# A change to a kernel

A Trainium2 kernel in raw Bass. Each change is traced through the code before it is run; then its result is given, and at the end why.

## The inputs

From the reference program:

~~~python
D_MODEL = 1024
BATCH = 1
SEQ = 1024
DEPTH = 1
LRU_WIDTH = 5 * D_MODEL // 4
LRU_BLOCKS = 16
LRU_BLOCK = LRU_WIDTH // LRU_BLOCKS
CONV_WIDTH = 4
LRU_C = 8.0
RW_HEAD = 64
RW_WIDTH = D_MODEL
RW_HEADS = RW_WIDTH // RW_HEAD
RW_DECAY_LORA = 64
RW_AAA_LORA = 64
RW_MV_LORA = 32
RW_GATE_LORA = 160
RW_LN_EPS = 64e-5
ATT_HEAD = 64
ATT_HEADS = D_MODEL // ATT_HEAD
ATT_KV_HEADS = ATT_HEADS // 4
ATT_GROUP = ATT_HEADS // ATT_KV_HEADS
ATT_WIDTH = ATT_HEADS * ATT_HEAD
KV_WIDTH = ATT_KV_HEADS * ATT_HEAD
WINDOW = 128
BLOCK = 128
D_FF = -(-8 * D_MODEL // (3 * 256)) * 256
N_BRANCH = 3
RMS_EPS = 1e-6
QK_EPS = 1e-6
NEG_INF = -1e30
RW_SIZES = (RW_WIDTH, RW_WIDTH, RW_WIDTH, RW_DECAY_LORA, RW_AAA_LORA, RW_GATE_LORA)
RW_COLS = sum(RW_SIZES)
RW_POINTS = tuple(int(v) for v in np.cumsum(RW_SIZES)[:-1])
IN_SIZES = (LRU_WIDTH, LRU_WIDTH, RW_COLS, ATT_WIDTH, KV_WIDTH, KV_WIDTH, N_BRANCH * D_MODEL)
IN_COLS = sum(IN_SIZES)
~~~

The reference program's inputs, by name, type and shape:

~~~text
x: float32 [1, 1024, 1024]
c: float32 [1, 1024]
w_ada: float32 [1, 1024, 6144]
b_ada: float32 [1, 6144]
w_in: float32 [1, 1024, 10528]
conv_w: float32 [1, 4, 1280]
conv_b: float32 [1, 1280]
lru_wa: float32 [1, 16, 80, 80]
lru_ba: float32 [1, 1280]
lru_wx: float32 [1, 16, 80, 80]
lru_bx: float32 [1, 1280]
lru_lambda: float32 [1, 1280]
w_lru_o: float32 [1, 1280, 1024]
rw_mu: float32 [1, 3360]
rw_w0: float32 [1, 1024]
rw_w2: float32 [1, 64, 1024]
rw_a0: float32 [1, 1024]
rw_a2: float32 [1, 64, 1024]
rw_g2: float32 [1, 160, 1024]
rw_kk: float32 [1, 1024]
rw_ka: float32 [1, 1024]
rw_rk: float32 [1, 1024]
rw_ln_w: float32 [1, 1024]
rw_ln_b: float32 [1, 1024]
rw_v0: float32 [0, 1024]
rw_v1: float32 [0, 1024, 32]
rw_v2: float32 [0, 32, 1024]
w_rw_o: float32 [1, 1024, 1024]
q_gain: float32 [1, 64]
k_gain: float32 [1, 64]
sinks: float32 [1, 16]
w_att_o: float32 [1, 1024, 1024]
w_out: float32 [1, 1024, 1024]
w_ffn_in: float32 [1, 1024, 5632]
w_ffn_out: float32 [1, 2816, 1024]
~~~

## The kernel

This version passes the check below. Parts that the changes do not touch are left out, as marked.

~~~python
import math
from contextlib import ExitStack
import numpy as np
import concourse.bass as bass
from concourse import mybir
F32 = mybir.dt.float32
F32R = mybir.dt.float32r
I32 = mybir.dt.int32
ALU = mybir.AluOpType
ACT = mybir.ActivationFunctionType
AX = mybir.AxisListType
P = 128
T = 1024
D = 1024
KT = D // P
LRU_W, LRU_BLK = 1280, 80
LRU_T = LRU_W // P
LRU_G = 5
RW_W, RW_H = 1024, 64
PAIRS = RW_W // P
KV_HEADS, HEAD = 4, 64
FF = 2816
FF_GROUP = 2
CHUNK = 64
# ... lines 25 to 54 left out
def constants():
# ... lines 56 to 69 left out
    for lv in range(LEVELS):
        s = 2 ** lv
        at = C_LV + 2 * lv * CHUNK
# ... lines 73 to 87 left out
class Block:
    def __init__(self, name, c, i=0):
        at = BASE[name] + c
        self.slot = at % 2
        self.before = i * PER[name] + at
        self.loads = i * (PER[name] // 2) + at // 2 - STREAM_START // 2
def build(nc, a, out):
    ctx = ExitStack()
    with ctx:
# ... lines 97 to 102 left out
        y_a, y_b, y_c, gates = dram("y_a", LRU_W), dram("y_b", RW_W), dram("y_c", D), dram("gates_sig", 3 * D)
        x_hi = sb("x_hi", [P, KT, T], F32R)
        x_lo = sb("x_lo", [P, KT, T], F32R)
        w_raw = sb("w_raw", [P, 2, 1024])
        w_hi = sb("w_hi", [P, 2, 1024], F32R)
        w_lo = sb("w_lo", [P, 2, 1024], F32R)
# ... lines 109 to 115 left out
        ARENA = 25472
        arena = sb("arena", [P, ARENA])
        ps = ctx.enter_context(nc.psum_tensor("ps", [P, 8, 512], F32))
        ident = keep[:, C_ID:C_ID + P]
        headsum = keep[:, C_BD:C_BD + P]
        ones = keep[:, C_ONE:C_ONE + P]
        def carve(sizes):
            at, got = 0, {}
            for name, n in sizes:
                got[name] = arena[:, at:at + n]
                at += n
            assert at <= ARENA, at
            return got
        def pair_of(slot):
            return ps[:, 2 * slot:2 * slot + 2, :]
        def halves(ap):
            return ap.rearrange("p (h n) -> p h n", h=2)
# ... lines 133 to 136 left out
        s_wsplit = sem("weights_split")
        s_dense = sem("dense_done")
        s_yb, s_gst, s_ya = (sem(n) for n in ("y_b_stored", "gate_stored", "y_a_stored"))
        s_yc = [sem(f"y_c_stored_{t}") for t in range(2)]
        stream_sems = [s_dense, s_whi, s_wsplit]
        engine_sems = {"pe": [s_dense], "act": [s_yb, s_gst, s_ya, *s_yc], "dve": [], "pool": [s_whi, s_wsplit]}
        def made_by(engine, *names):
            got = [sem(n) for n in names]
            engine_sems[engine] += got
            return got if len(got) > 1 else got[0]
# ... lines 147 to 160 left out
        def upto(n):
            return max(n, 0) + 1 if isinstance(n, int) else n + 1
# ... lines 163 to 179 left out
        def three_passes(dst, w, x, first, last):
            (wh, wl), (xh, xl) = w, x
            n = len(dst)
            for m, (wp, xp) in enumerate(((wh, xh), (wh, xl), (wl, xh))):
                for h in range(n):
                    ins = nc.tensor.matmul(dst[h], wp, xp[h], start=first and m == 0, stop=last and m == 2)
            return ins
        def dense(pe, blk, width=P, tiles=KT, first=0, ready=None):
            pe.wait_ge(s_wsplit, upto(blk.before + 1))
            dst = [ps[0:width, 2 * blk.slot + h, :] for h in range(2)]
            for k in range(tiles):
                if ready is not None:
                    made, before, steps = ready
                    pe.wait_ge(made, upto(before + (k + 1) * steps))
                w = [t[:, blk.slot, k * width:(k + 1) * width] for t in (w_hi, w_lo)]
                x = [[t[:, first + k, h * 512:(h + 1) * 512] for h in range(2)] for t in (x_hi, x_lo)]
                ins = three_passes(dst, w, x, k == 0, k == tiles - 1)
            ins.then_inc(s_dense, 1)
# ... lines 198 to 208 left out
        sinks_b = small[:, 16:32]
        gains = small[:, 32:34]
# ... lines 211 to 247 left out
        HEADS = (slice(0, 64), slice(64, 128))
# ... lines 249 to 277 left out
        LRU_ARENA = 14 * T + 8 + 20 * P + 2048 + 4 * P
        halo = lr["halo"].rearrange("p (s n) -> p s n", s=2)
        HALO_DONE = (1, 3, 5, 7, 8)
        l_halo = made_by("act", "lru_halo_ready")
        ada_w1 = lr["ada"].rearrange("p (s k m) -> p s k m", s=2, k=KT)
# ... lines 283 to 286 left out
        ADA_PHASE = 4
        ADA_G = (LRU_G - 1) * ADA_PHASE
        s_adb = [sem(f"later_ada_weights_loaded_{k}") for k in range(2)]
        l_ev, l_sa, l_rt, l_exp = made_by("act", "lru_block_evacuated", "lru_gates_ready", "lru_root_ready", "lru_decay_ready")
        l_pe, l_ada = made_by("pe", "lru_gates_done", "ada_sums_taken")
        l_cv, l_sq, l_u, l_out, l_z, gw_zero = made_by(
# ... lines 293 to 317 stand in the diff
        gtl = mg["gt"].rearrange("p (s n) -> p s n", s=2)
        mt = mg["t"].rearrange("p (s n) -> p s n", s=2)
        s_y = [sem("y_tile_loaded_0"), sem("y_tile_loaded_1")]
        s_g = [sem("gate_tile_loaded_0"), sem("gate_tile_loaded_1")]
        s_x2, s_out = [sem("x_loaded_again_0"), sem("x_loaded_again_1")], sem("out_stored")
        m_hi, m_sq, m_rt, m_sil, m_hh, m_o = made_by("act", "operand_high", "x2_squared", "x2_root", "silu_ready", "hidden_high", "out_copied")
        m_lo, m_ev, m_xt, m_res, m_n, m_nh, m_act, m_hl, m_dn = made_by(
            "dve", "operand_low", "merge_steps", "xT_ready", "residual_ready", "x2_rstd", "h2_steps", "hidden_ready", "hidden_low", "down_added")
        m_pe, m_ss, m_dd, m_op = made_by("pe", "xT_done", "x2_sums_done", "down_done", "out_transposed")
        BR = [("oa0", 4, "w_lru_o", 0, y_a, None), ("oa1", 3, "w_lru_o", 512, y_a, None), ("oa2", 3, "w_lru_o", 896, y_a, 0),
              ("oc0", 4, "w_att_o", 0, y_c, None), ("oc1", 4, "w_att_o", 512, y_c, 2),
              ("ob0", 4, "w_rw_o", 0, y_b, None), ("ob1", 4, "w_rw_o", 512, y_b, 1)]
        PARTS = (slice(0, 2), slice(2, 4))
        HALF = KT // 2
# ... lines 332 to 338 stand in the diff
            _n += 8 * M_EV[nm]
        EV_ALL = _n
        def first_step(n):
            nm = BR[n // 8][0]
            return EV0[nm] + n % 8 * M_EV[nm] + 1
        lam_s = made_by("dve", "lambda_steps")
        bias_t = sb("bias_t", [P, 4])
        eps_qk, eps_rms, eps_ln, one_b = bias_t[:, 0:1], bias_t[:, 0:1], bias_t[:, 1:2], bias_t[:, 2:3]
        lsc = sb("lsc", [P, 32])
        SOFT = 5 + 16 + 5 + 3
        PREP = ("L", "mid", "df", "ff", "Lc", "before", "kk", "gain", "k", "b", "rk", "al", "rt", "bt", "kt")
        VC = len(PREP)
        POST = 10
        VZ = 2
        STEPS = CHUNKS - 2
        N_Y1, N_XU = 2 * (LEVELS - 1), 4 * (LEVELS - 2) + 2
# ... lines 355 to 362 stand in the diff
            return i * N_Y1 + (lv - 1) * 2 + B + 1
        def xu_count(i, lv, B, o):
            return i * N_XU + ((lv - 1) * 4 + 2 * B + o if lv < LEVELS - 1 else (lv - 1) * 4 + B) + 1
        blockctx = ctx.enter_context(nc.Block())
        @blockctx.sync
        def _(sp):
# ... lines 369 to 381 left out
            sp.wait_ge(h_lo, upto(KT))
# ... lines 383 to 400 left out
            with sp.Fori(0, TURNS["lru"]) as g:
                for c, (kind, j) in enumerate(LRU_ORDER):
# ... lines 403 to 412 left out
                    if c in (4, 6, 8, 9):
                        first = ADA_PHASE * (4, 6, 8, 9).index(c)
# ... lines 415 to 520 left out
        def _(pe):
            mm = nc.tensor.matmul
# ... lines 523 to 552 left out
            def sums(dst_bank, lhs, x):
                for h in range(2):
                    ins = mm(ps[:, dst_bank + h, :], lhs, x[:, h * 512:(h + 1) * 512], start=True, stop=True)
                return ins
# ... lines 557 to 706 left out
            def lru_gates(g, j):
                pe.wait_ge(l_cv, upto(g * (4 * LRU_G) + 4 * min(j + 2, LRU_G)))
                pe.wait_ge(l_sa, upto(g * (2 * LRU_G) + 2 * j))
# ... lines 710 to 715 left out
                for q in range(2):
                    for h in range(2):
                        hs = slice(h * 512, (h + 1) * 512)
                        mm(ps[:, 4 + 2 * q + h, :], gw[:, j, q, 0, :], xa_t[:, j, hs], start=True, stop=False)
                        ins = mm(ps[:, 4 + 2 * q + h, :], gw[rows, j, q, 1, :], halo[rows, j % 2, hs], start=False, stop=True)
                ins.then_inc(l_pe, 1)
            with pe.Fori(0, TURNS["lru"]) as g:
                for c, (kind, j) in enumerate(LRU_ORDER):
                    pe.wait_ge(l_ev, upto(g * len(LRU_ORDER) + max(c - 1, 0)))
                    if c == 1:
                        pe.wait_ge(a_gate, upto(PAIRS * 3))
                    if kind == "y" and j > 0:
                        pe.wait_ge(ada_acc, upto(g * ADA_G + (ADA0 + ADA_PHASE * j)))
                        pe.wait_ge(l_sa, upto(g * (2 * LRU_G) + 2 * j))
                        for q in range(ADA_PHASE):
                            ins = mm(ps[:, 4, q:q + 1], ada_acc1[:, q, :], ones[:, 0:1], start=True, stop=True)
                        ins.then_inc(l_ada, 1)
# ... lines 733 to 807 stand in the diff
                        n = g * 8 + i * 2 + c
                        if n >= 2:
                            pe.wait_ge(m_ev, upto(first_step(n - 2)))
                        dense(pe, Block(nm, c, i), tiles=kts, first=HALF * (g % 2), ready=(m_lo, Y0[g], 1))
            for t in range(8):
# ... lines 813 to 815 left out
                for k in range(KT):
                    ins = pe.transpose(ps[:, 4 + 2 * (t % 2) + k // 4, (k % 4) * P:(k % 4 + 1) * P], yraw[:, t % 2, k * P:(k + 1) * P], ident)
                ins.then_inc(m_pe, 1)
            for half in range(2):
                first = (HALF * (len(BR) % 2) + HALF * half) % KT
# ... lines 821 to 836 left out
            def down(name, c0, i, turn):
                pe.wait_ge(m_hl, upto(turn * 2 + 2))
                for m in range(8):
# ... lines 840 to 847 left out
                    for k in range(FF_GROUP):
                        at = k * 512 + (m % 4) * P
# ... lines 850 to 868 left out
        def _(act):
# ... lines 870 to 903 left out
            with act.Fori(0, PAIRS) as i:
# ... lines 905 to 956 left out
                act.dma_start(y_b[bass.ds(i * P, P), :], rw["t2"]).then_inc(s_yb, 16)
            act.wait_ge(s_yb, upto(PAIRS * 16))
            with act.Fori(0, TURNS["lru"]) as g:
                for c, (kind, j) in enumerate(LRU_ORDER):
                    blk = Block("lru", c, g)
                    lp = lambda row: lru_par[:, bass.ds(g * LRU_G + (row + j), 1)]
                    if kind == "x":
                        act.wait_ge(s_dense, upto(blk.before + 1))
                        act.wait_ge(l_cv, upto(g * (4 * LRU_G) + 4 * j))
                        act.wait_ge(l_z, upto(1))
                        fn(halves(lr["xp"][:, 3:T + 3]), pair_of(blk.slot), ACT.Copy).then_inc(l_ev, 1)
# ... lines 968 to 970 left out
                    if j + 1 < LRU_G:
                        fn(halo[0:64, j % 2, :], xa_t[0:64, j + 1, :], ACT.Copy).then_inc(l_halo, 1)
                    if j > 0:
                        fn(halo[64:128, j % 2, :], xa_t[64:128, j - 1, :], ACT.Copy).then_inc(l_halo, 1)
                    act.wait_ge(s_dense, upto(blk.before + 1))
                    act.wait_ge(l_out, upto(g * LRU_G + j))
                    fn(halves(lr["gy"]), pair_of(blk.slot), ACT.Gelu_apprx_tanh).then_inc(l_ev, 1)
                    act.wait_ge(l_pe, upto(g * LRU_G + (j + 1)))
                    fn(halves(lr["ga"]), ps[:, 4:6, :], ACT.Sigmoid, bias=lp(LP_BA)).then_inc(l_sa, 1)
                    fn(halves(lr["gx"]), ps[:, 6:8, :], ACT.Sigmoid, bias=lp(LP_BX)).then_inc(l_sa, 1)
                    act.wait_ge(l_sa, upto(g * (2 * LRU_G) + (2 * j + 2)))
                    fn(lr["a2"], lr["ga"], ACT.Exp, scale=rate2[:, bass.ds(g * LRU_G + j, 1)]).then_inc(l_exp, 1)
                    fn(lr["aa"], lr["ga"], ACT.Exp, scale=rate[:, bass.ds(g * LRU_G + j, 1)]).then_inc(l_exp, 1)
                    act.wait_ge(l_sq, upto(g * LRU_G + (j + 1)))
# ... lines 985 to 1057 stand in the diff
            for m in range(KT):
                at = (HALF * (len(BR) % 2) + m) % KT
                if m == 0:
                    act.wait_ge(s_dense, upto(Block("ob1", 0).before))
                if m == HALF:
                    act.wait_ge(s_dense, upto(Block("wout0", 0).before))
                act.wait_ge(m_ev, upto(EV0["ob1"] + 3 * (m + 1)))
                fn(x_hi[:, at, :], mix[:, m, :], ACT.Copy).then_inc(m_hi, 1)
            act.wait_ge(m_ev, upto(EV_ALL))
            for t in range(8):
                act.wait_ge(m_pe, upto(t + 1))
                fn(x2[:, :, t * P:(t + 1) * P], ps[:, 4 + 2 * (t % 2):6 + 2 * (t % 2), :].rearrange("p b (k n) -> p (b k) n", n=P), ACT.Copy).then_inc(m_xt, 1)
            for k in range(KT):
                act.wait_ge(m_res, upto(KT + k + 1))
                if k >= 2:
                    act.wait_ge(m_ss, upto(k - 1))
                fn(mt[:, k % 2, :], x2[:, k, :], ACT.Square).then_inc(m_sq, 1)
            act.wait_ge(m_ss, upto(KT))
            fn(halves(yraw[:, 0, :]), ps[:, 4:6, :], ACT.Sqrt, scale=1.0 / D, bias=eps_rms).then_inc(m_rt, 1)
            for k in range(KT):
                act.wait_ge(m_nh, upto(2 * k + 1))
                fn(x_hi[:, k, :], mt[:, k % 2, :], ACT.Identity, bias=mod[:, MOD_SH2 + k:MOD_SH2 + k + 1]).then_inc(m_hi, 1)
            def hidden(blk, tile, t):
                act.wait_ge(s_dense, upto(blk.before + 1))
                act.wait_ge(m_act, upto(tile))
                fn(halves(gtl[:, 0, :]), pair_of(blk.slot), ACT.Silu).then_inc(m_sil, 1)
            def hidden_high(tile, t):
                act.wait_ge(m_act, upto(tile + 1))
                fn(hid_hi[:, t, :], mt[:, t, :], ACT.Copy).then_inc(m_hh, 1)
# ... lines 1087 to 1100 left out
        def _(dve):
# ... lines 1102 to 1104 left out
            def step(ins):
# ... lines 1106 to 1202 left out
            with dve.Fori(0, PAIRS) as i:
# ... lines 1204 to 1213 left out
                t1, t2, A, L, sig, bn, kt = (rw[n] for n in ("t1", "t2", "A", "L", "sig", "bn", "kt"))
# ... lines 1215 to 1223 left out
                prep("before", v.tensor_tensor(sig, L, sig, ALU.subtract))
                mixed(1, kt)
                prep("kk", v.tensor_scalar(t1, kt, par(PR_KK), None, ALU.mult))
# ... lines 1227 to 1230 left out
                prep("rk", v.scalar_tensor_tensor(rw["y1"], rt, par(PR_RK), kt, ALU.mult, ALU.mult))
# ... lines 1232 to 1344 left out
            def recur(g, j):
                dve.wait_ge(l_exp, upto(g * (2 * LRU_G) + (2 * j + 1)))
                v.tensor_scalar(a2, a2, 1.0, None, ALU.min).then_inc(l_sq, 1)
                dve.wait_ge(l_sa, upto(g * (2 * LRU_G) + (2 * j + 2)))
# ... lines 1349 to 1355 left out
                v.tensor_tensor_scan(gx, aa, gx, 0.0, ALU.mult, ALU.add).then_inc(l_u, 1)
                dve.wait_ge(l_u, upto(g * (3 * LRU_G) + (3 * j + 3)))
                dve.wait_ge(l_ev, upto(g * len(LRU_ORDER) + (LRU_AT["y", j] + 1)))
# ... lines 1359 to 1369 left out
                    if j + 1 < LRU_G:
                        later_ada(g, j)
                    recur(g, j)
            dve.wait_ge(l_out, upto(LRU_T))
# ... lines 1374 to 1452 stand in the diff
                dve.wait_ge(s_yc[t], upto(GROUPS * 16))
            gated = 0
            def split_y(g, part):
                if g < len(BR):
                    for k in range(BR[g][1])[part]:
                        low_y(g, k)
            for g, (nm, kts, _, _, _, gi) in enumerate(BR):
                for part in PARTS:
                    with dve.Fori(part.start, part.stop) as i:
                        for c in range(2):
# ... lines 1463 to 1466 left out
                            dve.wait_ge(s_dense, upto(blk.before + 1))
                            if nm in ("oa0", "oc0", "ob0"):
                                v.tensor_copy(partial, pair_of(blk.slot)).then_inc(m_ev, 1)
                            elif gi is None:
                                v.tensor_tensor(partial, pair_of(blk.slot), partial, ALU.add).then_inc(m_ev, 1)
                            else:
                                v.tensor_tensor(halves(t), pair_of(blk.slot), partial, ALU.add).then_inc(m_ev, 1)
# ... lines 1474 to 1483 left out
            for m in range(KT):
                at = (HALF * (len(BR) % 2) + m) % KT
# ... lines 1486 to 1552 left out
~~~

## The check

Each version is built for the chip and then run in the instruction-level simulator with its race detector on. The run must end, and the outputs must be finite and agree with the reference within bounds. A version can fail by a data race, a semaphore race, a deadlock, NaN or inf, wrong values, a read of memory that it has not written, or a refusal by the build. The simulator fills memory that was never written with NaN and refuses most reads of bytes that still belong to an earlier tile.

## Change 1, to the kernel above

~~~diff
--- before.py
+++ after.py
@@ -293,25 +293,33 @@
             "dve", "conv_steps", "decay_squared", "lru_input_steps", "lru_out_steps", "lru_zeroed", "lru_gate_weights_zeroed")
         s_gw = [sem(f"lru_gate_weights_loaded_{j}") for j in range(LRU_G)]
         GROUPS = KV_HEADS
-        UNITS = 16
-        at_ = carve([("k", 2 * (T + P)), ("v", 2 * 9 * HEAD), ("q1", 2 * T), ("yc", 2 * T), ("mask", 512), ("s", 4 * 512),
-                     ("pT", 4 * 512), ("sm", 64), ("pad", 72), ("kvt", T), ("t1", 2 * T), ("t2", 3 * T), ("q0", 2 * T)])
-        squares = at_["t1"].rearrange("p (s n) -> p s n", s=2)
-        roots = at_["t2"].rearrange("p (s n) -> p s n", s=3)
+        UNITS = 8
+        ALL = GROUPS * UNITS
+        at_ = carve([("k", 2 * (T + P)), ("yc", 2 * T), ("mask", 512), ("s", 3 * T), ("pT", 2 * T), ("q1", 2 * T), ("sm", 96), ("rq", 64), ("rk", 16),
+                     ("kss", 8), ("gk", 1), ("pad", 79), ("kvt", T), ("sq", 2 * T), ("q0", 2 * T), ("kv", 2 * 9 * P), ("kk", 512), ("kh", T)])
         ak = at_["k"].rearrange("p (g n) -> p g n", g=2)
-        av = at_["v"].rearrange("p (g b d) -> p g b d", g=2, b=9)
+        akv = at_["kv"].rearrange("p (g b d) -> p g b d", g=2, b=9)
         aq = [at_[f"q{k}"].rearrange("p (t n) -> p t n", t=2) for k in range(2)]
         ayc = at_["yc"].rearrange("p (t n) -> p t n", t=2)
-        asc = at_["s"].rearrange("p (u h n) -> p u h n", u=4, h=2)
-        apt = at_["pT"].rearrange("p (u m) -> p u m", u=4)
-        asm = at_["sm"].rearrange("p (u m) -> p u m", u=4)
+        asc = at_["s"].rearrange("p (u h n k) -> p u h n k", u=3, h=2, n=2)
+        apt = at_["pT"].rearrange("p (u m) -> p u m", u=2)
+        asm = at_["sm"].rearrange("p (u c h n) -> p u c h n", u=4, c=6, h=2)
+        SM_MAX, SM_NEG, SM_SUM, SM_SINK, SM_DEN, SM_INV = range(6)
+        rq = at_["rq"].rearrange("p (g t n h) -> p g t n h", g=2, t=2, h=2)
+        rk = at_["rk"].rearrange("p (g b) -> p g b", g=2)
+        kk3 = at_["kk"].rearrange("p (b d) -> p b d", d=HEAD)
+        kh4 = at_["kh"].rearrange("p (b o d) -> p b o d", o=2, d=HEAD)
+        squares = at_["sq"].rearrange("p (s n) -> p s n", s=2)
+        BANK_O, BANK_X, BANK_D, BANK_S, BANK_P = 0, 1, 2, 4, 6
+        FILL = 8
         s_am, s_kfirst = sem("attention_masks_loaded"), sem("k_half_loaded")
-        t_ns, t_vt, t_sc, t_pt, t_o = made_by("pe", "norm_sums_done", "v_transposed", "scores_done", "probs_transposed", "attention_out_done")
+        t_half, t_ns, t_vt, t_kt, t_sc, t_pt, t_o = made_by(
+            "pe", "projection_half_done", "norm_sums_done", "kv_transposed", "k_transposed_back", "scores_done", "probs_transposed", "attention_out_done")
         t_cp, t_sq, t_rt, t_v, t_e, t_ptc, t_oc, t_k2 = made_by(
-            "act", "kv_copied", "head_squares", "head_root", "v_ready", "exp_done", "probs_t_ready", "attention_out_ready", "k_second_half")
-        t_rc, t_n, t_d, t_p, t_z, t_dc = made_by("dve", "head_rsqrt", "head_normed", "softmax_steps", "probs_ready", "att_zeroed", "denominator_steps")
+            "act", "projection_copied", "head_squares", "head_root", "kv_ready", "exp_done", "probs_t_ready", "attention_out_ready", "k_ready")
+        t_rc, t_n, t_d, t_p, t_z, t_dc = made_by("dve", "head_rsqrt", "k_normed", "softmax_steps", "probs_ready", "att_zeroed", "denominator_steps")
         mg = carve([("x2", KT * T), ("mix", KT * T), ("gt", 2 * T), ("t", 2 * T), ("pad", 1536), ("yraw", 2 * T)])
-        assert 20 * T + 1536 >= 12296 + 8 * T and LRU_ARENA <= ARENA
+        assert 20 * T + 1536 >= 12296 + 7 * T + 2 * 9 * P - 512 and LRU_ARENA <= ARENA
         x2 = mg["x2"].rearrange("p (k n) -> p k n", k=KT)
         mix = mg["mix"].rearrange("p (k n) -> p k n", k=KT)
         yraw = mg["yraw"].rearrange("p (s n) -> p s n", s=2)
@@ -332,7 +340,7 @@
         NY = sum(kts for _, kts, *_ in BR)
         Y0 = [sum(kts for _, kts, *_ in BR[:g]) for g in range(len(BR))]
         M_EV = {"oa0": 1, "oa1": 1, "oa2": 2, "oc0": 1, "oc1": 3, "ob0": 1, "ob1": 3}
-        Y_TICKS = (2, 5, 8, 11)
+        Y_TICKS = tuple(ALL - UNITS + k for k in (1, 3, 5, 7))
         EV0, _n = {}, 0
         for nm, *_ in BR:
             EV0[nm] = _n
@@ -355,8 +363,10 @@
         XP0, XM0 = 3, 6
         N_PAR_DMA = 7 + 2 + 1 + 4 + 1
         nsinks = sb("nsinks", [P, 16])
-        def nsink(gg, t):
-            return nsinks[:, gg * 4 + 2 * t:gg * 4 + 2 * t + 2]
+        def by_sink(tile, gg, t):
+            return tile[:, gg * 4 + 2 * t:gg * 4 + 2 * t + 2].unsqueeze(2).broadcast_to([P, 2, 2])
+        def unit(U):
+            return U // UNITS, U % UNITS // 4, U % 4 * 2
         def halves2(ap):
             return ap.rearrange("p o (h n) -> p (o h) n", h=2)
         def y1_count(i, lv, B):
@@ -733,75 +743,119 @@
                     dense(pe, Block("lru", c, g))
                     if kind == "y":
                         lru_gates(g, j)
-            def project(gg):
-                if gg >= 2:
-                    before = (gg - 1) * UNITS
-                    pe.wait_ge(t_oc, upto(before))
-                    pe.wait_ge(t_d, upto(before * 4))
-                    pe.wait_ge(t_ptc, upto(before))
-                for c in range(3):
+            def project(gg, first, last):
+                for step in range(first, last):
+                    c, h, k = step // 16, step // 8 % 2, step % 8
                     n = gg * 3 + c
-                    if gg == 0 and c < 2:
-                        pe.wait_ge(l_ev, upto(2 * LRU_T))
-                        if c == 1:
-                            pe.wait_ge(l_sa, upto(2 * LRU_T))
-                    else:
-                        pe.wait_ge(t_cp, upto(n - 1))
-                    dense(pe, Block("att", n))
-                    if c == 1:
-                        pe.wait_ge(t_cp, upto(n))
-                        for b in range(8):
-                            ins = pe.transpose(ps[:, 6 + b // 4, (b % 4) * P:(b % 4 + 1) * P], at_["kvt"][:, b * P:(b + 1) * P], ident)
-                        ins.then_inc(t_vt, 1)
-                    if c > 0:
-                        pe.wait_ge(t_sq, upto(n))
-                        pe.wait_ge(t_rt, upto(n - 1))
-                        sums(4, headsum, squares[:, (n - 1) % 2, :]).then_inc(t_ns, 1)
-                pe.wait_ge(t_sq, upto(n + 1))
-                pe.wait_ge(t_v, upto(gg + 1))
-                sums(6, headsum, squares[:, n % 2, :]).then_inc(t_ns, 1)
-            def attend(gg):
-                pe.wait_ge(t_n, upto(gg * 3 + 3))
-                pe.wait_ge(t_k2, upto(gg + 1))
-                pe.wait_ge(t_v, upto(gg + 1))
-                done = min(gg + 2, GROUPS) * 3
-                pe.wait_ge(t_cp, upto(done))
-                pe.wait_ge(t_rt, upto(done))
-                for tick in range(UNITS + 3):
-                    if tick < UNITS:
-                        u, t, n = tick, tick // 8, tick % 8
-                        if u >= 2:
-                            pe.wait_ge(t_d, upto((gg * UNITS + u - 2) * 4 + 1))
-                        for h in range(2):
-                            hp = slice(64 * h, 64 * h + 64)
-                            ins = mm(ps[:, 4 - 2 * (u % 2) + h, 0:256], aq[gg % 2][hp, t, n * P:(n + 1) * P], ak[hp, gg % 2, n * P:n * P + 256], start=True, stop=True)
-                        ins.then_inc(t_sc, 1)
-                    if 0 <= tick - 2 < UNITS:
-                        u = tick - 2
-                        pe.wait_ge(t_p, upto((gg * UNITS + u) * 2 + 2))
-                        if u >= 2:
-                            pe.wait_ge(t_ptc, upto(gg * UNITS + u - 1))
-                        for h in range(2):
-                            for kb in range(2):
-                                ins = pe.transpose(ps[:, 6 + u % 2, (2 * h + kb) * P:(2 * h + kb + 1) * P], asc[:, u % 4, h, kb * P:(kb + 1) * P], ident)
-                        ins.then_inc(t_pt, 1)
-                    if 0 <= tick - 3 < UNITS:
-                        u, t, n = tick - 3, (tick - 3) // 8, (tick - 3) % 8
-                        pe.wait_ge(t_ptc, upto(gg * UNITS + u + 1))
-                        if u >= 2:
-                            pe.wait_ge(t_oc, upto(gg * UNITS + u - 1))
-                        for h in range(2):
-                            hp = slice(64 * h, 64 * h + 64)
-                            for kb in range(2):
-                                ins = mm(ps[hp, u % 2, 0:P], av[:, gg % 2, n + kb, :], apt[:, u % 4, (2 * h + kb) * P:(2 * h + kb + 1) * P], start=kb == 0, stop=kb == 1)
-                        ins.then_inc(t_o, 1)
-            project(0)
-            for gg in range(GROUPS):
-                if gg + 1 < GROUPS:
-                    project(gg + 1)
-                attend(gg)
-            pe.wait_ge(t_oc, upto(64))
-            pe.wait_ge(t_ptc, upto(64))
+                    blk = Block("att", n)
+                    if k == 0:
+                        pe.wait_ge(s_wsplit, upto(blk.before + 1))
+                        if n == 0:
+                            pe.wait_ge(l_ev, upto(2 * LRU_T - 1))
+                        else:
+                            pe.wait_ge(t_cp, upto(2 * n + h - 1))
+                    w = [t[:, blk.slot, k * P:(k + 1) * P] for t in (w_hi, w_lo)]
+                    x = [[t[:, k, h * 512:(h + 1) * 512]] for t in (x_hi, x_lo)]
+                    ins = three_passes([ps[:, BANK_D + h, :]], w, x, k == 0, k == KT - 1)
+                    if k == KT - 1:
+                        ins.then_inc(s_dense if h else t_half, 1)
+            def kv_to_tokens(gg, hb):
+                pe.wait_ge(t_cp, upto(6 * gg + hb + 1))
+                if hb == 1:
+                    pe.wait_ge(t_v, upto(2 * gg + 1))
+                elif gg == 0:
+                    pe.wait_ge(l_ev, upto(2 * LRU_T))
+                else:
+                    pe.wait_ge(t_rt, upto(2 * gg))
+                for b in range(4):
+                    ins = pe.transpose(ps[:, BANK_X, b * P:(b + 1) * P], at_["kvt"][:, (4 * hb + b) * P:(4 * hb + b + 1) * P], ident)
+                ins.then_inc(t_vt, 1)
+            def k_back(gg, hb):
+                pe.wait_ge(t_n, upto(3 * gg + 3))
+                if hb == 0:
+                    pe.wait_ge(t_v, upto(2 * gg + 2))
+                else:
+                    pe.wait_ge(t_k2, upto(2 * gg + 1))
+                for b in range(4):
+                    ins = pe.transpose(ps[:, BANK_X, b * P:(b + 1) * P], at_["kh"][:, (4 * hb + b) * P:(4 * hb + b + 1) * P], ident)
+                ins.then_inc(t_kt, 1)
+            def q_norms(gg):
+                pe.wait_ge(t_sq, upto(2 * gg + 2))
+                pe.wait_ge(t_k2, upto(2 * gg + 2))
+                for t in range(2):
+                    for n in range(8):
+                        at = t * 16 + n * 2
+                        ins = mm(ps[:, BANK_X, at:at + 2], squares[:, t, n * P:(n + 1) * P], headsum[:, 0:P:64], start=True, stop=True)
+                ins.then_inc(t_ns, 1)
+            def scores(U):
+                gg, t, n0 = unit(U)
+                pe.wait_ge(t_k2, upto(2 * gg + 2))
+                pe.wait_ge(t_cp, upto(2 * (3 * gg + t + 1) + 2))
+                if U == 0:
+                    pe.wait_ge(t_z, upto(4))
+                    pe.wait_ge(l_sa, upto(2 * LRU_T))
+                else:
+                    pe.wait_ge(t_d, upto((U - 1) * 5 + 1))
+                for nn in range(2):
+                    n = n0 + nn
+                    for h, hp in enumerate(HEADS):
+                        ins = mm(ps[:, BANK_S + h, nn * 256:(nn + 1) * 256], aq[gg % 2][hp, t, n * P:(n + 1) * P], ak[hp, gg % 2, n * P:n * P + 256], start=True, stop=True)
+                ins.then_inc(t_sc, 1)
+            def turn_probs(U):
+                pe.wait_ge(t_p, upto(U + 1))
+                pe.wait_ge(t_ptc, upto(U))
+                if U == 0:
+                    pe.wait_ge(l_sa, upto(2 * LRU_T))
+                for h in range(2):
+                    for nn in range(2):
+                        for kb in range(2):
+                            at = (2 * nn + kb) * P
+                            ins = pe.transpose(ps[:, BANK_P + h, at:at + P], asc[:, U % 3, h, nn, kb * P:(kb + 1) * P], ident)
+                ins.then_inc(t_pt, 1)
+            def weigh_values(U):
+                gg, t, n0 = unit(U)
+                pe.wait_ge(t_ptc, upto(U + 1))
+                pe.wait_ge(t_oc, upto(U))
+                for nn in range(2):
+                    for kb in range(2):
+                        for h, hp in enumerate(HEADS):
+                            at = h * 512 + (2 * nn + kb) * P
+                            ins = mm(ps[hp, BANK_O, nn * P:(nn + 1) * P], akv[:, gg % 2, n0 + nn + kb, HEAD:P], apt[:, U % 2, at:at + P], start=kb == 0, stop=kb == 1)
+                ins.then_inc(t_o, 1)
+            project(0, 0, 12)
+            kv_to_tokens(0, 0)
+            project(0, 12, 18)
+            kv_to_tokens(0, 1)
+            project(0, 18, 34)
+            k_back(0, 0)
+            project(0, 34, 42)
+            k_back(0, 1)
+            project(0, 42, 48)
+            q_norms(0)
+            for tick in range(ALL + 3):
+                nx, j = tick // UNITS + 1, tick % UNITS
+                fill = FILL * j if nx < GROUPS and j < 6 else None
+                if tick < ALL:
+                    scores(tick)
+                if fill is not None:
+                    project(nx, fill, fill + 3)
+                if nx < GROUPS and j in (1, 2):
+                    kv_to_tokens(nx, j - 1)
+                if nx < GROUPS and j in (4, 5):
+                    k_back(nx, j - 4)
+                if 0 <= tick - 2 < ALL:
+                    turn_probs(tick - 2)
+                if fill is not None:
+                    project(nx, fill + 3, fill + 6)
+                if 0 <= tick - 3 < ALL:
+                    weigh_values(tick - 3)
+                if fill is not None:
+                    project(nx, fill + 6, fill + 8)
+                if nx < GROUPS and j == 6:
+                    q_norms(nx)
+            pe.wait_ge(t_oc, upto(ALL))
+            pe.wait_ge(t_ptc, upto(ALL))
+            pe.wait_ge(t_cp, upto(6 * GROUPS))
             for g, (nm, kts, *_) in enumerate(BR):
                 for i in range(4):
                     for c in range(2):
@@ -985,73 +1039,102 @@
                     fn(lr["a2"], lr["a2"], ACT.Sqrt, scale=-1.0, bias=one_b).then_inc(l_rt, 1)
                     act.wait_ge(l_out, upto(g * LRU_G + (j + 1)))
                     act.dma_start(y_a[bass.ds(g * (LRU_G * P) + j * P, P), :], lr["ya"]).then_inc(s_ya, 16)
-            def project(gg):
-                def copy_and_square(c):
-                    n = gg * 3 + c
-                    blk = Block("att", n)
-                    tile = at_["kvt"] if c == 0 else aq[gg % 2][:, c - 1, :]
+            def copy_half(gg, c, h):
+                n = gg * 3 + c
+                blk = Block("att", n)
+                if h == 0:
+                    act.wait_ge(t_half, upto(n + 1))
+                else:
                     act.wait_ge(s_dense, upto(blk.before + 1))
-                    if c == 0 and gg > 0:
-                        act.wait_ge(t_n, upto(n - 2))
-                        act.wait_ge(t_vt, upto(gg))
-                    if c > 0 and gg >= 2:
-                        act.wait_ge(t_sc, upto((gg - 1) * UNITS))
-                    fn(halves(tile), pair_of(blk.slot), ACT.Copy).then_inc(t_cp, 1)
-                    act.wait_ge(t_cp, upto(n + 1))
-                    if n >= 2:
-                        act.wait_ge(t_ns, upto(n - 1))
-                    fn(squares[:, n % 2, :], tile, ACT.Square).then_inc(t_sq, 1)
-                def root(c):
-                    n = gg * 3 + c
-                    act.wait_ge(t_ns, upto(n + 1))
-                    if gg > 0:
-                        act.wait_ge(t_n, upto(n - 2))
-                    banks = ps[:, 6:8, :] if c == 2 else ps[:, 4:6, :]
-                    fn(halves(roots[:, c, :]), banks, ACT.Sqrt, scale=1.0 / HEAD, bias=eps_qk).then_inc(t_rt, 1)
-                copy_and_square(0)
-                copy_and_square(1)
-                act.wait_ge(t_vt, upto(gg + 1))
+                if c == 0:
+                    act.wait_ge(t_vt, upto(2 * gg + h - 1))
+                else:
+                    act.wait_ge(t_sc, upto((gg - 1) * UNITS))
+                tile = at_["kvt"] if c == 0 else aq[gg % 2][:, c - 1, :]
+                fn(tile[:, h * 512:(h + 1) * 512], ps[:, BANK_D + h, :], ACT.Copy).then_inc(t_cp, 1)
+            def square(gg, t):
+                act.wait_ge(t_cp, upto(6 * gg + 2 * t + 4))
+                act.wait_ge(t_ns, upto(gg))
+                fn(squares[:, t, :], aq[gg % 2][:, t, :], ACT.Square).then_inc(t_sq, 1)
+            def kv_tokens(gg, hb):
+                act.wait_ge(t_vt, upto(2 * gg + hb + 1))
+                act.wait_ge(t_o, upto((gg - 1) * UNITS))
                 act.wait_ge(t_z, upto(4))
-                fn(av[:, gg % 2, 1:9, :], ps[:, 6:8, :].rearrange("p b (n e) -> p (b n) e", e=P)[:, :, 64:128], ACT.Copy).then_inc(t_v, 1)
-                root(0)
-                copy_and_square(2)
-                root(1)
-                root(2)
-                act.wait_ge(t_n, upto(gg * 3 + 1))
-                fn(ak[64:128, gg % 2, P:T + P], ak[0:64, gg % 2, P:T + P], ACT.Copy).then_inc(t_k2, 1)
-            def attend(gg):
-                for tick in range(UNITS + 3):
-                    if tick < UNITS:
-                        u = tick
-                        act.wait_ge(t_d, upto((gg * UNITS + u) * 4 + 4))
-                        sm = asm[:, u % 4, :]
-                        for h in range(2):
-                            fn(asc[:, u % 4, h, :], asc[:, u % 4, h, :], ACT.Exp, bias=sm[:, 2 + h:3 + h], accum_out=sm[:, 4 + h:5 + h]).then_inc(t_e, 1)
-                        fn(sm[:, 6:8], sm[:, 6:8], ACT.Exp).then_inc(t_e, 1)
-                    if 0 <= tick - 2 < UNITS:
-                        u = tick - 2
-                        act.wait_ge(t_pt, upto(gg * UNITS + u + 1))
-                        fn(apt[:, u % 4, :], ps[:, 6 + u % 2, :], ACT.Copy).then_inc(t_ptc, 1)
-                    if 0 <= tick - 3 < UNITS:
-                        u, t, n = tick - 3, (tick - 3) // 8, (tick - 3) % 8
-                        act.wait_ge(t_o, upto(gg * UNITS + u + 1))
-                        if n == 0:
-                            act.wait_ge(s_yc[t], upto(gg * 16))
-                        fn(ayc[:, t, n * P:(n + 1) * P], ps[:, u % 2, 0:P], ACT.Copy).then_inc(t_oc, 1)
-                        if n == 7:
-                            act.wait_ge(t_oc, upto(gg * UNITS + u + 1))
-                            act.dma_start(y_c[(gg * 2 + t) * P:(gg * 2 + t + 1) * P, :], ayc[:, t, :]).then_inc(s_yc[t], 16)
-                    if gg == GROUPS - 1 and tick in Y_TICKS:
-                        high_y(0, Y_TICKS.index(tick))
+                fn(akv[:, gg % 2, 1 + 4 * hb:5 + 4 * hb, :], ps[:, BANK_X, :].rearrange("p (b d) -> p b d", b=4), ACT.Copy).then_inc(t_v, 1)
+            def k_root(gg):
+                act.wait_ge(t_n, upto(3 * gg + 2))
+                fn(rk[:, gg % 2, :], at_["kss"], ACT.Sqrt, scale=1.0 / HEAD, bias=eps_qk).then_inc(t_rt, 1)
+            def k_scaled(gg, hb):
+                act.wait_ge(t_kt, upto(2 * gg + hb + 1))
+                act.wait_ge(t_sc, upto((gg - 1) * UNITS))
+                act.wait_ge(t_z, upto(6))
+                fn(ak[:, gg % 2, P + hb * 512:P + (hb + 1) * 512], ps[:, BANK_X, :], ACT.Copy, scale=at_["gk"]).then_inc(t_k2, 1)
+            def q_root(gg):
+                act.wait_ge(t_ns, upto(gg + 1))
+                act.wait_ge(t_d, upto((gg - 1) * UNITS * 5))
+                fn(rq[:, gg % 2, :, :, :].rearrange("p t n h -> p (t n h)"), ps[:, BANK_X, 0:32], ACT.Sqrt, scale=1.0 / HEAD, bias=eps_qk).then_inc(t_rt, 1)
+            def exps(U):
+                gg, t, n0 = unit(U)
+                act.wait_ge(t_d, upto(U * 5 + 5))
+                sm, sc = asm[:, U % 4, :, :, :], asc[:, U % 3, :, :, :]
+                for h in range(2):
+                    for nn in range(2):
+                        fn(sc[:, h, nn, :], sc[:, h, nn, :], ACT.Exp, bias=sm[:, SM_NEG, h, nn:nn + 1], scale=rq[:, gg % 2, t, n0 + nn, h:h + 1],
+                           accum_out=sm[:, SM_SUM, h, nn:nn + 1]).then_inc(t_e, 1)
+                fn(sm[:, SM_SINK, :, :], sm[:, SM_SINK, :, :], ACT.Exp).then_inc(t_e, 1)
+            def probs_copy(U):
+                act.wait_ge(t_pt, upto(U + 1))
+                act.wait_ge(t_o, upto(U - 1))
+                fn(halves(apt[:, U % 2, :]), ps[:, BANK_P:BANK_P + 2, :], ACT.Copy).then_inc(t_ptc, 1)
+            def out_copy(U):
+                gg, t, n0 = unit(U)
+                act.wait_ge(t_o, upto(U + 1))
+                if n0 == 0:
+                    act.wait_ge(s_yc[t], upto(gg * 16))
+                fn(ayc[:, t, n0 * P:(n0 + 2) * P], ps[:, BANK_O, 0:256], ACT.Copy).then_inc(t_oc, 1)
+                if n0 == 6:
+                    act.wait_ge(t_oc, upto(U + 1))
+                    act.dma_start(y_c[(gg * 2 + t) * P:(gg * 2 + t + 1) * P, :], ayc[:, t, :]).then_inc(s_yc[t], 16)
             def high_y(g, k):
                 act.wait_ge(s_dense, upto(Block(BR[max(g - 1, 0)][0], 0).before))
                 act.wait_ge(s_y[(Y0[g] + k) % 2], 16 * ((Y0[g] + k) // 2 + 1))
                 fn(x_hi[:, HALF * (g % 2) + k, :], yraw[:, (Y0[g] + k) % 2, :], ACT.Copy).then_inc(m_hi, 1)
-            project(0)
-            for gg in range(GROUPS):
-                if gg + 1 < GROUPS:
-                    project(gg + 1)
-                attend(gg)
+            copy_half(0, 0, 0)
+            kv_tokens(0, 0)
+            copy_half(0, 0, 1)
+            kv_tokens(0, 1)
+            k_root(0)
+            copy_half(0, 1, 0)
+            copy_half(0, 1, 1)
+            square(0, 0)
+            k_scaled(0, 0)
+            copy_half(0, 2, 0)
+            k_scaled(0, 1)
+            copy_half(0, 2, 1)
+            square(0, 1)
+            q_root(0)
+            for tick in range(ALL + 3):
+                nx, j = tick // UNITS + 1, tick % UNITS
+                if tick < ALL:
+                    exps(tick)
+                if 0 <= tick - 2 < ALL:
+                    probs_copy(tick - 2)
+                if nx < GROUPS and j in (1, 2):
+                    kv_tokens(nx, j - 1)
+                if nx < GROUPS and j == 3:
+                    k_root(nx)
+                if nx < GROUPS and j in (4, 5):
+                    k_scaled(nx, j - 4)
+                if 0 <= tick - 3 < ALL:
+                    out_copy(tick - 3)
+                if nx < GROUPS and j < 6:
+                    copy_half(nx, j // 2, j % 2)
+                    if j in (3, 5):
+                        square(nx, j // 2 - 1)
+                if nx < GROUPS and j == 6:
+                    q_root(nx)
+                if tick in Y_TICKS:
+                    high_y(0, Y_TICKS.index(tick))
             for g in range(1, len(BR)):
                 for k in range(BR[g][1]):
                     high_y(g, k)
@@ -1374,79 +1457,81 @@
             dve.wait_ge(s_ya, upto(LRU_T * 16))
             for g in range(2):
                 v.memset(ak[:, g, 0:P], 0.0).then_inc(t_z, 1)
-                v.memset(av[:, g, 0, :], 0.0).then_inc(t_z, 1)
+                v.memset(akv[:, g, 0, :], 0.0).then_inc(t_z, 1)
             dve.wait_ge(gain_sem, 64)
             v.tensor_scalar(nsinks[:, :], sinks_b, -1.0, None, ALU.mult).then_inc(t_z, 1)
-            dve.wait_ge(t_z, upto(5))
+            v.scalar_tensor_tensor(at_["gk"], gains[:, 0:1], HEAD ** -0.5, gains[:, 1:2], ALU.mult, ALU.mult).then_inc(t_z, 1)
+            dve.wait_ge(t_z, upto(6))
             amask = at_["mask"].rearrange("p (o m) -> p o m", o=2)
-            PIECES = 4
-            def invert(gg, c, piece=slice(0, T)):
-                n = gg * 3 + c
-                dve.wait_ge(t_rt, upto(n + 1))
-                t = roots[:, c, piece]
-                v.reciprocal(t, t).then_inc(t_rc, 1)
-            def norm(gg, c):
-                r = roots[:, c, :]
-                n = gg * 3 + c
-                dve.wait_ge(t_rc, upto(n + 1 if gg == 0 else n + 1 + (PIECES - 1) * (gg - (c < 2))))
-                if c == 0:
-                    v.scalar_tensor_tensor(ak[0:64, gg % 2, P:T + P], at_["kvt"][0:64, :], gains[0:64, 1:2], r[0:64, :], ALU.mult, ALU.mult).then_inc(t_n, 1)
+            def k_sums(gg):
+                k = akv[:, gg % 2, 1:9, 0:HEAD]
+                dve.wait_ge(t_v, upto(2 * gg + 2))
+                v.tensor_tensor(kk3, k, k, ALU.mult).then_inc(t_n, 1)
+                dve.wait_ge(t_n, upto(3 * gg + 1))
+                dve.wait_ge(t_rt, upto(2 * gg - 1))
+                v.tensor_reduce(at_["kss"], kk3, AX.X, ALU.add).then_inc(t_n, 1)
+            def k_norm(gg):
+                dve.wait_ge(t_rt, upto(2 * gg + 1))
+                v.reciprocal(rk[:, gg % 2, :], rk[:, gg % 2, :]).then_inc(t_rc, 1)
+                dve.wait_ge(t_rc, upto(2 * gg + 1))
+                dve.wait_ge(t_kt, upto(2 * gg))
+                v.tensor_tensor(kh4, akv[:, gg % 2, 1:9, 0:HEAD].unsqueeze(2).broadcast_to([P, 8, 2, HEAD]),
+                                rk[:, gg % 2, :].unsqueeze(2).unsqueeze(3).broadcast_to([P, 8, 2, HEAD]), ALU.mult).then_inc(t_n, 1)
+            def q_rsqrt(gg):
+                dve.wait_ge(t_rt, upto(2 * gg + 2))
+                r = rq[:, gg % 2, :, :, :].rearrange("p t n h -> p (t n h)")
+                v.reciprocal(r, r).then_inc(t_rc, 1)
+                dve.wait_ge(t_rc, upto(2 * gg + 2))
+            def peaks(U):
+                gg, t, n0 = unit(U)
+                sm, sc = asm[:, U % 4, :, :, :], asc[:, U % 3, :, :, :]
+                dve.wait_ge(t_sc, upto(U + 1))
+                if U >= 3:
+                    dve.wait_ge(t_pt, upto(U - 2))
+                if n0 == 0:
+                    mask = amask.unsqueeze(1).broadcast_to([P, 2, 2, 256])
                 else:
-                    q = aq[gg % 2][:, c - 1, :]
-                    v.scalar_tensor_tensor(q, q, gains[:, 0:1], r, ALU.mult, ALU.mult).then_inc(t_n, 1)
-            def project(gg):
-                for c in range(3 if gg == 0 else 2):
-                    invert(gg, c)
-                    if c == 0 and gg >= 2:
-                        dve.wait_ge(t_sc, upto((gg - 1) * UNITS))
-                    norm(gg, c)
-            def attend(gg):
-                for tick in range(UNITS + 1):
-                    if tick < UNITS:
-                        u, t, n = tick, tick // 8, tick % 8
-                        U = gg * UNITS + u
-                        sm, sc = asm[:, u % 4, :], asc[:, u % 4, :, :]
-                        sk = sinks_b[:, gg * 4 + 2 * t:gg * 4 + 2 * t + 2]
-                        dve.wait_ge(t_sc, upto(U + 1))
-                        if u >= 4:
-                            dve.wait_ge(t_pt, upto(U - 3))
-                        v.scalar_tensor_tensor(sc, ps[:, 4 - 2 * (u % 2):6 - 2 * (u % 2), 0:256], HEAD ** -0.5,
-                                               amask[:, min(n, 1), :].unsqueeze(1).broadcast_to([P, 2, 256]), ALU.mult, ALU.add).then_inc(t_d, 1)
-                        dve.wait_ge(t_d, upto(U * 4 + 1))
-                        v.tensor_reduce(sm[:, 0:2], sc, AX.X, ALU.max).then_inc(t_d, 1)
-                        dve.wait_ge(t_d, upto(U * 4 + 2))
-                        v.scalar_tensor_tensor(sm[:, 2:4], sm[:, 0:2], -1.0, nsink(gg, t), ALU.mult, ALU.min).then_inc(t_d, 1)
-                        dve.wait_ge(t_d, upto(U * 4 + 3))
-                        v.tensor_tensor(sm[:, 6:8], sk, sm[:, 2:4], ALU.add).then_inc(t_d, 1)
-                    if tick >= 1:
-                        u = tick - 1
-                        U = gg * UNITS + u
-                        sm, sc = asm[:, u % 4, :], asc[:, u % 4, :, :]
-                        dve.wait_ge(t_e, upto(U * 3 + 3))
-                        v.tensor_tensor(sm[:, 8:10], sm[:, 4:6], sm[:, 6:8], ALU.add).then_inc(t_dc, 1)
-                        dve.wait_ge(t_dc, upto(U * 2 + 1))
-                        v.reciprocal(sm[:, 10:12], sm[:, 8:10]).then_inc(t_dc, 1)
-                        dve.wait_ge(t_dc, upto(U * 2 + 2))
-                        for h in range(2):
-                            v.tensor_scalar(sc[:, h, :], sc[:, h, :], sm[:, 10 + h:11 + h], None, ALU.mult).then_inc(t_p, 1)
-                    if gg + 1 < GROUPS and 2 <= tick < 2 + PIECES:
-                        width = T // PIECES
-                        invert(gg + 1, 2, slice((tick - 2) * width, (tick - 1) * width))
-                    if gg + 1 < GROUPS and tick == 2 + PIECES:
-                        norm(gg + 1, 2)
-                    if gg == GROUPS - 1 and tick - 1 in Y_TICKS:
-                        low_y(0, Y_TICKS.index(tick - 1))
+                    mask = amask[:, 1:2, :].unsqueeze(1).broadcast_to([P, 2, 2, 256])
+                v.tensor_tensor(sc, ps[:, BANK_S:BANK_S + 2, :].rearrange("p h (n k) -> p h n k", n=2), mask, ALU.add).then_inc(t_d, 1)
+                dve.wait_ge(t_d, upto(U * 5 + 1))
+                v.tensor_reduce(sm[:, SM_MAX, :, :], sc, AX.X, ALU.max).then_inc(t_d, 1)
+                dve.wait_ge(t_d, upto(U * 5 + 2))
+                neg = sm[:, SM_NEG, :, :]
+                v.scalar_tensor_tensor(neg, sm[:, SM_MAX, :, :], -1.0, rq[:, gg % 2, t, n0:n0 + 2, :].rearrange("p n h -> p h n"), ALU.mult, ALU.mult).then_inc(t_d, 1)
+                dve.wait_ge(t_d, upto(U * 5 + 3))
+                v.tensor_tensor(neg, neg, by_sink(nsinks, gg, t), ALU.min).then_inc(t_d, 1)
+                dve.wait_ge(t_d, upto(U * 5 + 4))
+                v.tensor_tensor(sm[:, SM_SINK, :, :], by_sink(sinks_b, gg, t), neg, ALU.add).then_inc(t_d, 1)
+            def divide(U):
+                sm, sc = asm[:, U % 4, :, :, :], asc[:, U % 3, :, :, :]
+                dve.wait_ge(t_e, upto(U * 5 + 5))
+                v.tensor_tensor(sm[:, SM_DEN, :, :], sm[:, SM_SUM, :, :], sm[:, SM_SINK, :, :], ALU.add).then_inc(t_dc, 1)
+                dve.wait_ge(t_dc, upto(U * 2 + 1))
+                v.reciprocal(sm[:, SM_INV, :, :], sm[:, SM_DEN, :, :]).then_inc(t_dc, 1)
+                dve.wait_ge(t_dc, upto(U * 2 + 2))
+                v.tensor_tensor(sc, sc, sm[:, SM_INV, :, :].unsqueeze(3).broadcast_to([P, 2, 2, 256]), ALU.mult).then_inc(t_p, 1)
             def low_y(g, k):
                 at = HALF * (g % 2) + k
                 dve.wait_ge(m_hi, upto(Y0[g] + k + 1))
                 v.tensor_tensor(x_lo[:, at, :], yraw[:, (Y0[g] + k) % 2, :], x_hi[:, at, :].bitcast(F32), ALU.subtract).then_inc(m_lo, 1)
-            project(0)
-            for gg in range(GROUPS):
-                if gg + 1 < GROUPS:
-                    project(gg + 1)
-                if gg == 0:
-                    dve.wait_ge(s_am, 16)
-                attend(gg)
+            k_sums(0)
+            k_norm(0)
+            q_rsqrt(0)
+            dve.wait_ge(s_am, 16)
+            for tick in range(ALL + 1):
+                nx, j = tick // UNITS + 1, tick % UNITS
+                if tick < ALL:
+                    peaks(tick)
+                if tick >= 1:
+                    divide(tick - 1)
+                if nx < GROUPS and j == 2:
+                    k_sums(nx)
+                if nx < GROUPS and j == 3:
+                    k_norm(nx)
+                if nx < GROUPS and j == 6:
+                    q_rsqrt(nx)
+                if tick - 1 in Y_TICKS:
+                    low_y(0, Y_TICKS.index(tick - 1))
             v.tensor_scalar(mod[:, MOD_SC2:MOD_SC2 + 8], mod[:, MOD_SC2:MOD_SC2 + 8], 1.0, None, ALU.add).then_inc(ada_fix, 1)
             dve.wait_ge(ada_fix, upto(2))
             for t in range(2):
~~~

### Trace

1. Hunks in order.
 - Hunk 1, lines 293-317: `UNITS` 16 to 8, `ALL` = 32. Arena re-carved (`kv`, `kk`, `kh`, `rq`, `rk`, `kss`, `gk`, `sq`, `s` in 3 slots, `pT` in 2). Banks: O=0, X=1, D=2-3, S=4-5, P=6-7. New semaphores `t_half` and `t_kt`.
 - Hunk 2: `Y_TICKS` = 25, 27, 29, 31.
 - Hunk 3: `by_sink`, `unit`.
 - Hunk 4, PE: projection cut into one-bank pieces, K and V transposed to tokens, K transposed back, q sums, a flat loop over 35 ticks.
 - Hunk 5, ACT: matching copies, roots, exps, flat loop.
 - Hunk 6, DVE: `t_z` reaches 6; `k_sums`, `k_norm`, `q_rsqrt`, `peaks`, `divide`, flat loop over 33 ticks.

2. Arena. 2304+2048+512+3072+2048+2048+96+64+16+8+1+79 = 12296. `kvt` ends at 13320, `sq` at 15368, `q0` at 17416, `kv` at 19720, `kk` at 20232, `kh` at 21256. The assert's right side is 12296+7168+2304-512 = 21256 against 22016, so it holds. `yraw` starts at 22016, clear of all of it.

3. Handover from the LRU phase. Is anything written too early? Only the first half of `kvt` is written before a `t_z` wait, and `kvt` keeps its old offset 12296. Everything later on ACT follows `act.wait_ge(t_z, upto(4))` in `kv_tokens(0, 0)`, which follows DVE's wait on `s_ya`. The wait of the mask's DMA is left out. `l_ev` at 19 for bank 2 is right only if the last LRU block sits in slot 0. `BASE` is left out, though the separate wait for 20 before bank 1 fits that reading. Whether `gains[64:128, 1:2]` is loaded is also left out. These stay open.

4. PSUM written-bits. `weigh_values` interleaves the two heads in bank 0, but they are partitions 0-63 and 64-127. The Trainium skill's PSUM page makes the zero region the bank times the written quadrants, so the heads do not clear each other. Block `nn` finishes both `kb` before `nn`=1 starts. In `scores` the two row tiles write banks 4 and 5. `q_norms` writes disjoint columns, each matmul complete. No partial sum is lost.

5. Layouts. `q_norms` puts t, n, h at t*16+2n+h, as `rq` is carved. `kh4` doubles K, so its transpose fills both 64-row halves of `ak`. The scale moves into `gk` and `rq`, with `neg` = -max*rq. The arithmetic agrees with the exp's `scale`.

6. Counts per unit. `t_d` rises 5, `t_e` 5, `t_dc` 2, `t_p` 1. `peaks(3)` reuses score slot 0 after `t_pt` reaches 1, the turn of unit 0. Per group: `t_cp` 6, `t_vt` 2, `t_v` 2, `t_kt` 2, `t_k2` 2, `t_n` 3, `t_rt` 2. Waits such as `t_cp` at 6gg+2t+4 match. `upto` adds one throughout, a common offset.

7. Prologue. PE runs steps 0-11 and then needs `t_cp` 1, which comes from `t_half` 1. `kv_to_tokens(0, 1)` needs `t_cp` 2 and `t_v` 1; ACT does `kv_tokens(0, 0)`, whose `t_o` bound is max(-8, 0) = 0, then `copy_half(0, 0, 1)`. At step 32 PE needs `t_cp` 3, behind `k_root(0)`, behind `k_sums(0)`, fed by `t_v` 2. `k_back(0, 0)` and `(0, 1)` meet ACT's order. It completes.

8. Group 0 ticks, filling group 1. At tick 1 PE transposes the first half (`t_cp` 7, from ACT tick 0), and ACT's `kv_tokens(1, 0)` has `t_o` bound 0. At tick 2 `kv_to_tokens(1, 1)` needs `t_cp` 8 and `t_v` 3, both from ACT tick 1. Tick 3 has `k_root` and `k_norm`; ticks 4 and 5 have `k_back`; tick 6 has `q_norms`, with `t_sq` 4 from tick 5. No cycle here.

9. Group 1 ticks, filling group 2. Does the reuse of `akv[:, 0]` fit the tick order? ACT's `kv_tokens(2, 0)` is at j = 1, tick 9, and waits `act.wait_ge(t_o, upto((gg - 1) * UNITS))`, that is 8 completed `weigh_values`, units 0 to 7. PE issues `weigh_values(tick - 3)`, so unit 7 comes at tick 10. At the end of PE tick 9 only units 0 to 6 are issued, and `t_o` stands at 7.

10. Can PE reach unit 7 while ACT stands there? PE tick 10 in order:
 - `scores(10)` needs `t_d` 46, from `peaks(9)`. DVE gives it.
 - `project(2, 16, 19)` has n = 7, h = 0 and needs `t_cp` 13. Copies: 12 for groups 0 and 1, plus `copy_half(2, 0, 0)` at ACT tick 8, so 13. It passes.
 - `kv_to_tokens(2, 1)` has `pe.wait_ge(t_cp, upto(6 * gg + hb + 1))`, which is 14. The 14th copy is `copy_half(2, 0, 1)`, at the end of ACT tick 9, after `kv_tokens(2, 0)` in ACT's program. It also needs `t_v` 5, which is the increment of that very `kv_tokens(2, 0)`.
 - `turn_probs(8)` and `weigh_values(7)` stand after it.

11. So ACT waits for `t_o` 8, which only `weigh_values(7)` gives. PE waits before it for `t_cp` 14 and `t_v` 5, which only ACT beyond its wait gives. Could another engine raise any of these? `made_by` gives `t_o` to PE and `t_cp`, `t_v` to ACT, and no other printed line increments them. The Trainium skill's architecture page gives each engine its own instruction stream, synchronised only through semaphores, so nothing steps past a wait. The cycle does not depend on timing.

12. Remaining places. `k_scaled(2, 0)` waits `t_sc` 8 at tick 12, long met. `q_root(2)` waits `t_d` 40 at tick 14, met. `copy_half` for q of group 2 waits `t_sc` 8 at tick 10, met. Only the `t_o` bound falls later than its tick. Group 3 would repeat it at tick 17, which needs `weigh_values(15)` of tick 18.

13. Weighing. The open points of step 3 rest on unseen lines. The cycle of steps 9 to 11 is certain on every schedule: group 0 and the start of group 1 run, then PE stops in tick 10 and ACT in tick 9, with DVE soon behind. The forecast is a deadlock.

Verdict before the run: it deadlocks (chance of passing: 3 in 100).

### Result

The version deadlocked.

~~~text
DeadlockException: Deadlock detected!
simulate(): machine quiescent with 6 timeline(s) still parked — deadlock:
  Core 0: PE waits for ACT, ACT waits for PE.
  The program has branches, so an instruction said to be still to come may never run.
  Core 0: PE is stuck at I-5458 (EventSemaphore, just before kernel.py:771): projection_copied (Sem213) is 14 and must be >= 15. ACT I-10124 (Activation, kernel.py:1054) would add 1, but comes 4 instructions after I-10118, where ACT is stuck; 10 more instructions would add to it.
  Core 0: ACT is stuck at I-10118 (EventSemaphore, just before kernel.py:1063): attention_out_done (Sem212) is 8 and must be >= 9. PE I-5491 (Matmult, kernel.py:823) would add 1, but comes 31 instructions after I-5458, where PE is stuck; 24 more instructions would add to it.
  Core 0: PL is stuck at I-1703 (EventSemaphore, just before kernel.py:177): dense_done (Sem106) is 81 and must be >= 82. PE I-5550 (Matmult, kernel.py:185) would add 1, but comes 85 instructions after I-5458, where PE is stuck; 88 more instructions would add to it.
  Core 0: DVE is stuck at I-12650 (TensorTensor, kernel.py:1469): kv_ready (Sem216) is 5 and must be >= 7. ACT I-10119 (Activation, kernel.py:1063) would add 1, but comes 1 instruction after I-10118, where ACT is stuck; 3 more instructions would add to it.
  Core 0: SP is stuck at I-602 (EventSemaphore, just before kernel.py:171): weights_split (Sem105) is 83 and must be >= 84. PL I-1706 (TensorTensor, kernel.py:179) would add 1, but comes 2 instructions after I-1703, where PL is stuck; 32 more instructions would add to it.
~~~

## Trying a fix

Steps 9 to 11 found it: `projection_copied` 14 of 15 is PE's `t_cp` wait, and `attention_out_done` 8 of 9 is ACT's `t_o` wait, in group 2. A repair must put the second V handover behind unit 7's `weigh_values`, with dependants following.

~~~diff
--- before.py
+++ after.py
@@ -840,8 +840,8 @@
                 if fill is not None:
                     project(nx, fill, fill + 3)
-                if nx < GROUPS and j in (1, 2):
-                    kv_to_tokens(nx, j - 1)
-                if nx < GROUPS and j in (4, 5):
-                    k_back(nx, j - 4)
+                if nx < GROUPS and j in (2, 3):
+                    kv_to_tokens(nx, j - 2)
+                if nx < GROUPS and j in (5, 6):
+                    k_back(nx, j - 5)
                 if 0 <= tick - 2 < ALL:
                     turn_probs(tick - 2)
@@ -852,5 +852,5 @@
                 if fill is not None:
                     project(nx, fill + 6, fill + 8)
-                if nx < GROUPS and j == 6:
+                if nx < GROUPS and j == 7:
                     q_norms(nx)
             pe.wait_ge(t_oc, upto(ALL))
@@ -1120,10 +1120,10 @@
                 if 0 <= tick - 2 < ALL:
                     probs_copy(tick - 2)
-                if nx < GROUPS and j in (1, 2):
-                    kv_tokens(nx, j - 1)
-                if nx < GROUPS and j == 3:
+                if nx < GROUPS and j in (2, 3):
+                    kv_tokens(nx, j - 2)
+                if nx < GROUPS and j == 4:
                     k_root(nx)
-                if nx < GROUPS and j in (4, 5):
-                    k_scaled(nx, j - 4)
+                if nx < GROUPS and j in (5, 6):
+                    k_scaled(nx, j - 5)
                 if 0 <= tick - 3 < ALL:
                     out_copy(tick - 3)
@@ -1132,5 +1132,5 @@
                     if j in (3, 5):
                         square(nx, j // 2 - 1)
-                if nx < GROUPS and j == 6:
+                if nx < GROUPS and j == 7:
                     q_root(nx)
                 if tick in Y_TICKS:
@@ -1525,9 +1525,9 @@
                 if tick >= 1:
                     divide(tick - 1)
-                if nx < GROUPS and j == 2:
+                if nx < GROUPS and j == 3:
                     k_sums(nx)
-                if nx < GROUPS and j == 3:
+                if nx < GROUPS and j == 4:
                     k_norm(nx)
-                if nx < GROUPS and j == 6:
+                if nx < GROUPS and j == 7:
                     q_rsqrt(nx)
                 if tick - 1 in Y_TICKS:
~~~

For group 2, ACT now waits for `t_o` 8 in tick 10, and PE issues `weigh_values(7)` there before `kv_to_tokens(2, 1)` in tick 11. Group 3 shifts alike. No wait or count changes, and `q_rsqrt` ends in tick 15, before `peaks(16)`. The new risk is slight. A hidden one is the merge phase: `gt` overlies the new place of `kv`, and the wait of its load is left out. Passing is likely. Chance of passing: 84 in 100.

The patched version passed the check.

The pass confirms the moved order, in the simulator only, as no chip ran it. The patch cures the cycle; each refill handover gives up one tick of lead. "A repair must" is too strong: a third `akv` slot would also remove the early reuse. Nor is moving PE's handover alone enough: `weigh_values(7)` also waits for `t_oc` 7, from `out_copy(6)`, which stood behind ACT's `t_o` wait in tick 9, so the patch has to move `kv_tokens` too. Moving the q stages from 6 to 7 recounts as unneeded, since `q_norms` could still follow `k_back` in tick 6; no run tested it alone. The `gt` risk was named without the left-out wait.

## Why change 1 failed

The deciding rule is in the code: two in-order streams each wait for an increment that stands behind the other's wait, and `upto((gg - 1) * UNITS)` asks for a unit that the three-tick lag of `weigh_values` has not yet issued. In the earlier kernel `project(gg + 1)` ran between `attend(gg - 1)` and `attend(gg)`, so the slot's last readers had already been issued. A chip would be harmed too (not run): the Trainium skill's hang page names unsatisfiable semaphore waits as a cause of hangs.

The trace in hindsight. The forecast was right. Steps 9 to 11 decided it and hold; the message also bears out step 13's "DVE soon behind". Step 12's forecast for group 3 was not run, but recounts: tick 17 would need unit 15 of tick 18. Step 3 left the slot parity, mask wait and gain rows open on left-out lines. The deadlock settles none of them directly; the patched version's pass speaks for them in the simulator, since the patch moves only tick conditions and touches none of those lines. The trace named no second fault, and the pass showed none.

To carry over. When a phased loop becomes a software pipeline that prefetches a later group, compare the tick at which each buffer-reuse wait stands with the tick at which its last reader is issued, and check whether that reader's engine must first pass a wait fed from behind the first one.
